# A change to a kernel

A Trainium2 kernel in Tile. Each change is traced through the code before it is run; then its result is given, and at the end why.

## The inputs

From the reference program:

~~~python
D_MODEL = 1024
BATCH = 1
SEQ = 1024
DEPTH = 1
HD = 64
QBLK = 128
A_GROUPS = 3
A_HEADS = 8
A_PATTERNS = ((128, 1), (512, 4), (2048, 16))
A_QKV_W = A_GROUPS * A_HEADS * HD
BRANCH_W = A_HEADS * HD
B_HEADS = 8
B_KV = 2
NSA_CMP_BLK = 32
NSA_CMP_STRIDE = 16
NSA_CMP_HIDDEN = 256
NSA_SEL_BLK = 64
NSA_N_SEL = 16
NSA_WINDOW = 512
C_HEADS = 8
C_KV = 2
C_WINDOW = 128
N_BRANCH = 3
DEEPNORM_ALPHA = (2 * DEPTH) ** 0.25
DEEPNORM_BETA = (8 * DEPTH) ** -0.25
LN_EPS = 1e-5
NEG = -1e30
FORCE_SCORE = 1e4
ATTN_SCALE = HD ** -0.5
IN_WIDTHS = (A_QKV_W, A_QKV_W, A_QKV_W, BRANCH_W,
             B_HEADS * HD, B_KV * HD, B_KV * HD, B_KV * HD, B_KV * HD, B_KV * HD, B_KV * HD,
             BRANCH_W, B_HEADS * 3,
             C_HEADS * HD, C_KV * HD, C_KV * HD, BRANCH_W,
             N_BRANCH * D_MODEL)
IN_COLS = sum(IN_WIDTHS)
kernel_name = "hybrid_dilated_nsa_swa_gated_deepnorm"
_drawn_inputs = setup_inputs
def setup_inputs(seed: int = 0) -> dict:
    key = jax.random.key(seed)
    ks = jax.random.split(key, 11)
    x = jax.random.normal(ks[0], (BATCH, SEQ, D_MODEL), jnp.float32)
    w_in = jax.random.normal(ks[1], (DEPTH, D_MODEL, IN_COLS), jnp.float32) * D_MODEL ** -0.5
    b_in = 0.02 * jax.random.normal(ks[2], (DEPTH, IN_COLS), jnp.float32)
    w_cmp1 = jax.random.normal(ks[3], (DEPTH, 2, NSA_CMP_BLK * HD, NSA_CMP_HIDDEN), jnp.float32) * (NSA_CMP_BLK * HD) ** -0.5
    w_cmp2 = jax.random.normal(ks[4], (DEPTH, 2, NSA_CMP_HIDDEN, HD), jnp.float32) * NSA_CMP_HIDDEN ** -0.5
    cmp_pos = 0.02 * jax.random.normal(ks[5], (DEPTH, 2, NSA_CMP_BLK, HD), jnp.float32)
    sinks = 0.5 * jax.random.normal(ks[6], (DEPTH, C_HEADS), jnp.float32)
    w_branch = jax.random.normal(ks[7], (DEPTH, N_BRANCH, BRANCH_W, D_MODEL), jnp.float32) * (BRANCH_W ** -0.5 * DEEPNORM_BETA)
    w_out = jax.random.normal(ks[8], (DEPTH, D_MODEL, D_MODEL), jnp.float32) * (D_MODEL ** -0.5 * DEEPNORM_BETA)
    ln_g = 1.0 + 0.02 * jax.random.normal(ks[9], (DEPTH, D_MODEL), jnp.float32)
    ln_b = 0.02 * jax.random.normal(ks[10], (DEPTH, D_MODEL), jnp.float32)
    return {"x": x, "w_in": w_in, "b_in": b_in, "w_cmp1": w_cmp1, "w_cmp2": w_cmp2,
            "cmp_pos": cmp_pos, "sinks": sinks, "w_branch": w_branch, "w_out": w_out,
            "ln_g": ln_g, "ln_b": ln_b}
def setup_inputs(seed=0):
    import zlib
    import numpy as np
    out = dict(_drawn_inputs(seed))
    spreads = {}
    factors = {'b_in': 8.0, 'cmp_pos': 64.0, 'sinks': 23.617, 'ln_g': 8.107, 'ln_b': 8.315}
    for name, (base, spread) in spreads.items():
        noise = np.random.default_rng([zlib.crc32(name.encode()), seed]).standard_normal(out[name].shape)
        drawn = base * np.exp(spread * noise) if base else spread * noise
        out[name] = __import__('jax').numpy.asarray(drawn.astype(out[name].dtype))
    for name, factor in factors.items():
        out[name] = (out[name] * factor).astype(out[name].dtype)
    return out
~~~

## The kernel

This version passes the check below. Parts that the changes do not touch are left out, as marked.

~~~python
from contextlib import ExitStack
import numpy as np
import concourse.bass as bass
import concourse.tile as tile
from concourse import mybir
from concourse._compat import with_exitstack
F32 = mybir.dt.float32
F32R = mybir.dt.float32r
AF = mybir.ActivationFunctionType
OP = mybir.AluOpType
PSUM = bass.MemoryType.PSUM
P = 128
S = 1024
D = 1024
KT = 8
NB = 8
BIG = 1.0e30
INIT = 3.0e38
ALPHA = 2.0 ** 0.25
EPS = 1e-5
SEL_W, CMP_W = 1024, 120
TILES = {}
# ... lines 23 to 31 left out
    TILES[_x] = _n
# ... lines 33 to 35 left out
        TILES[_x, _p] = _n
# ... lines 37 to 41 left out
NT = _n
# ... lines 43 to 46 left out
    at = dict(zip(names, np.concatenate([[0], np.cumsum(w)[:-1]])))
    cols = np.zeros((NT, P), np.int64)
    i = np.arange(P)
    for key, n in TILES.items():
        if isinstance(key, str):
            cols[n] = at[key] + i
        elif key[0] in ("aq", "ak", "av"):
# ... lines 54 to 82 left out
    rows = (p >= 31).astype(f)
    return np.concatenate([ident, rows, sel, far, cmp_, g1, g2, g0, c], axis=1)
C_ID, C_ROW, C_SEL = 0, 128, 129
C_A = C_SEL + SEL_W + P + CMP_W
C_C = C_A + 768
B_STRIP = SEL_W + P + CMP_W
NG, NH, NE, NPS = 23, 36, 4, 4
LAG_MID, LAG_BACK = 3.5, 2.0
NWOP = 9
C1, C2 = 2, 4
AHEAD, AHEAD_LAST, Y_FIRST = 2, 2, "b"
A_BR = dict(by_tile=1, wide=True)
C_BR = dict(by_tile=1)
NPR = 3
C_FIRST, B_FIRST = (2, 0), (5, 3)
A_FILL = {(0, 0): 1, (0, 2): 2, (0, 3): 3, (0, 4): 3, (0, 5): 1, (0, 6): 1, (0, 7): 1, (3, 5): 1, (3, 7): 1}
T_FILL = ((0, 1), (1, 1), (1, 1), (1, 2))
ORDER = {"c": ((0, 1, 2, 3), (4, 5, 6, 7)), "b": ((0, 1, 2, 3), (6, 7, 4, 5))}
@with_exitstack
def trunk(ctx: ExitStack, tc: tile.TileContext, xt, x, w, wg, bt, bv, bg, w1, w2, pos, sinks, wbr, wout,
          lng, lnb, const, out):
    nc = tc.nc
    a_slope = [float(2.0 ** (-8.0 * (i + 1) / 24)) for i in range(24)]
    b_slope = [float(2.0 ** -(i + 1)) for i in range(8)]
    cpool = ctx.enter_context(tc.tile_pool(name="cpool", bufs=1))
    dpsum = tc.tile_pool(name="psum", bufs=8, space=PSUM)
    psum = dpsum.__enter__()
    dram = ctx.enter_context(tc.tile_pool(name="dram", bufs=1, space=bass.MemoryType.DRAM))
    ident = cpool.tile([P, P], F32, name="ident")
    btile = cpool.tile([P, NT], F32, name="btile")
    sink = cpool.tile([P, 8], F32, name="sink")
    nsink = cpool.tile([P, 8], F32, name="nsink")
    gts = cpool.tile([P, 8, 24], F32, name="gts")
    rowm = cpool.tile([P, 1], F32, name="rowm")
    ydram, ystored = {}, {}
    hdram = {}
    def load(dst, src):
        nc.sync.dma_start(out=dst, in_=src)
    def store(dst, src):
        nc.sync.dma_start(out=dst, in_=src)
    free = {"act": 0.0, "dve": 0.0, "pool": 0.0, "now": 0.0}
    def busy(e, us):
        free[e] = max(free[e], free["now"]) + us
    def pick(**us):
        e = min(us, key=lambda k: max(free[k], free["now"]) + us[k])
        busy(e, us[e])
        return e
    def width(ap):
        return int(np.prod(ap.shape[1:])) / 1000.0
    def evac_copy(o, i):
        n = width(i)
        if pick(act=0.05 + 0.84 * n, dve=0.07 + 1.04 * n) == "act":
            nc.scalar.copy(o, i)
        else:
            nc.vector.tensor_copy(o, i)
    def high(o, i):
        n = width(i)
        if pick(act=0.1 + 0.84 * n, dve=0.07 + 0.53 * n) == "act":
            nc.scalar.copy(o, i)
        else:
            nc.vector.tensor_copy(o, i)
    def combine(op, o, a, b):
        n = width(a)
        e = nc.gpsimd if pick(dve=0.07 + 1.04 * n, pool=0.1 + 2.2 * n) == "pool" else nc.vector
        e.tensor_tensor(o, a, b, op=op)
    def split(o_hi, o_lo, i):
        high(o_hi, i)
        combine(OP.subtract, o_lo, i, o_hi.bitcast(F32))
    def mm3(ps, hi, lo, mh, ml, first, last):
        n = len(mh)
        for k in range(n):
            h, l = hi[:, k * P:(k + 1) * P], lo[:, k * P:(k + 1) * P]
            nc.tensor.matmul(ps, h, mh[k], start=(first and k == 0), stop=False, skip_group_check=True)
            nc.tensor.matmul(ps, h, ml[k], start=False, stop=False, skip_group_check=True)
            nc.tensor.matmul(ps, l, mh[k], start=False, stop=(last and k == n - 1), skip_group_check=True)
    XOPS = ("b11", "t4", "b22", "t3", "b21", "t2", "t1")
    dpool = tc.tile_pool(name="dpool", bufs=2)
    dp = dpool.__enter__()
    xh, xl = {}, {}
    for o in XOPS:
        xh[o] = [dp.tile([P, 512], F32R, name=f"xh_{o}{j}", bufs=1) for j in range(4)]
        xl[o] = [dp.tile([P, 512], F32R, name=f"xl_{o}{j}", bufs=1) for j in range(4)]
    pairs = [(("mg", 0, 0), ("mg", 0, 1)), (("mg", 0, 2), ("mg", 0, 3)), (("cq", 0), ("cq", 1)), (("cq", 2), ("cq", 3)), ("ck", "cv")]
    for p in (0, 2):
        for g in range(3):
            pairs += [((t, p, g), (t, p + 1, g)) for t in ("aq", "ak")]
# ... lines 169 to 172 left out
    for b in range(3):
        pairs += [(("mg", b, d), ("mg", b, d + 1)) for d in range(0, 8, 2) if b or d > 2]
    order = pairs[::-1]
    def weights(n1, n2):
        return dp.tile([P, 2, 1024], F32, tag="raw", name=f"w{n1}", bufs=2), n1, n2
    def wsplit(v, o, n, hi, lo, e):
        both = dp.tile([P, 2, 512], F32R, tag="wop", name=f"{o}_{n}", bufs=NWOP)
        hi[o], lo[o] = both[:, 0], both[:, 1]
        nc.scalar.copy(hi[o], v)
        e.tensor_sub(lo[o], v, hi[o].bitcast(F32))
    def w_sums(v, raw, e):
        v["a11"], v["a12"], v["a22"] = raw[:, 0, :512], raw[:, 0, 512:], raw[:, 1, 512:]
        e.tensor_add(v["s1"], raw[:, 1, :512], v["a22"])
        e.tensor_sub(v["s2"], v["s1"], v["a11"])
        e.tensor_sub(v["s4"], v["a12"], v["s2"])
        e.tensor_sub(v["s3"], v["a11"], raw[:, 1, :512])
    def xsplit(o, j, v):
        nc.scalar.copy(xh[o][j], v)
        nc.vector.tensor_sub(xl[o][j], v, xh[o][j].bitcast(F32))
    def two(tag, name, bufs):
        t_ = dp.tile([P, 2, 512], F32, tag=tag, name=name, bufs=bufs)
        return t_[:, 0], t_[:, 1]
    wgt = dp.tile([P, 4 * KT, 32], F32, tag="tm", name="wgt", bufs=3)[:, :KT]
    load(wgt, wg)
    gp = psum.tile([P, NB, 24], F32, tag="ps", name="gp")
    early = []
    def start_pair(k1, k2):
        raw, n1, n2 = weights(TILES[k1], TILES[k2])
        load(raw[:, 0], w[n1])
        u = {"raw": raw, "hi": {}, "lo": {}, "done": 0}
        u["ps"] = [psum.tile([P, 512], F32, tag="ps", name=f"de{n1}_{i}") for i in range(2)]
        for i, o in enumerate(("a11", "a12")):
            wsplit(raw[:, 0, i * 512:(i + 1) * 512], o, n1, u["hi"], u["lo"], nc.vector)
        early.append(u)
    ts = []
    def tsplits():
        j, v = ts.pop(0)
        for o in ("t2", "t1", "t3", "t4"):
            xsplit(o, j, v[o])
    for j in range(4):
        r = []
        for i in range(2):
            if 2 * j + i < 5:
                t_ = dp.tile([P, S], F32, tag="out", name=f"xr{i}{j}", bufs=5)
                load(t_, xt[j + 4 * i])
                r.append((t_[:, :512], t_[:, 512:]))
            else:
                t_ = dp.tile([P, 2, 512], F32, tag="wop", name=f"xr{i}{j}", bufs=NWOP)
# ... lines 221 to 234 left out
        nc.vector.tensor_sub(v["t1"], r[0][1], v["b11"])
        nc.vector.tensor_sub(v["t2"], v["b22"], v["t1"])
        nc.vector.tensor_sub(v["t3"], v["b22"], r[0][1])
        nc.vector.tensor_sub(v["t4"], v["b21"], v["t2"])
# ... lines 239 to 249 left out
        if j == 3:
            load(btile, bt)
            for i, (u, (k1, k2)) in enumerate(zip(early, order)):
# ... lines 253 to 256 left out
                u["ps"].append(psum.tile([P, 512], F32, tag="ps", name=f"de{TILES[k1]}_2"))
# ... lines 258 to 260 left out
    def small_setup():
        load(ident, const[:, C_ID:C_ID + P])
        load(rowm, const[:, C_ROW:C_ROW + 1])
        load(sink, sinks.to_broadcast([P, 8]))
        nc.vector.tensor_scalar(nsink, sink, -1.0, None, op0=OP.mult)
    def gates_b():
        bgb = dp.tile([P, 24], F32, tag="sel2", name="bgb", bufs=1)
        load(bgb, bg.to_broadcast([P, 24]))
        nc.vector.tensor_tensor(gts, gp, bgb[:, None, :].to_broadcast([P, 8, 24]), op=OP.add)
        nc.scalar.activation(gts, gts, AF.Tanh, scale=0.5)
        nc.vector.tensor_scalar(gts, gts, 0.5, 0.5, op0=OP.mult, op1=OP.add)
        nc.vector.tensor_scalar(gts[:, 0, 0:24:3], gts[:, 0, 0:24:3], rowm, None, op0=OP.mult)
    def stack(key, o):
        hi = [dp.tile([P, S], F32R, tag="out", name="hi", bufs=5) for s in range(2)]
        half_ = [(slice(0, 64), slice(64, 128)), (slice(64, 128), slice(0, 64))]
        if key[0] == "aq":
            def view(t):
                return t.rearrange("p (b i r) -> p b r i", b=8, r=4)
            for t, (a, b) in zip(hi, half_):
                to = t.rearrange("p (b r i) -> p b r i", b=8, r=4)
                nc.scalar.copy(to[a], view(o)[a])
                nc.vector.tensor_sub(to[b], view(o)[a], to[a].bitcast(F32))
            return hi
        if key[0] in ("bq", "cq"):
            for s, (t, (a, b)) in enumerate(zip(hi, half_)):
                c = -0.125 / b_slope[key[1] + 4 * s]
                nc.scalar.mul(t[a], o[a], c)
                nc.vector.scalar_tensor_tensor(t[b], o[a], c, t[a].bitcast(F32), op0=OP.mult, op1=OP.subtract)
            return hi
        lo = [o.bitcast(F32R), dp.tile([P, S], F32R, tag="out", name="lo", bufs=5)]
        for s in range(2):
            nc.scalar.copy(hi[s][half_[s][0]], o[half_[s][0]])
        for s in (1, 0):
            a, b = half_[s]
            nc.vector.tensor_copy(hi[s][b], hi[s][a].bitcast(F32))
            nc.vector.tensor_sub(lo[s][a], o[a], hi[s][a].bitcast(F32))
            nc.vector.tensor_copy(lo[s][b], lo[s][a].bitcast(F32))
        return hi + lo
    def early_sums(u, k1, c1):
        n1 = TILES[k1]
        u["c1"] = c1
        nc.scalar.copy(u["c1"], u["ps"][0])
        u["o1"] = dp.tile([P, S], F32, tag="out", name=f"o{n1}", bufs=5)
        nc.vector.scalar_tensor_tensor(u["o1"][:, :512], u["ps"][1], btile[:, n1:n1 + 1], u["c1"],
                                       op0=OP.add, op1=OP.add)
    def dense_pair(k1, k2, queue, u):
        n1, n2 = TILES[k1], TILES[k2]
        if u:
            raw, hi, lo = u["raw"], u["hi"], u["lo"]
        else:
            raw, hi, lo = weights(n1, n2)[0], {}, {}
            load(raw[:, 0], w[n1])
            load(raw[:, 1], w[n2])
        if k1[0] == "aq":
            nc.vector.tensor_scalar(raw, raw, -0.125, None, op0=OP.mult)
            b1, b2 = btq[:, n1:n1 + 1], btq[:, n2:n2 + 1]
        else:
            b1, b2 = btile[:, n1:n1 + 1], btile[:, n2:n2 + 1]
        v = u["v"] if u else dict(zip(("s1", "s2", "s3", "s4"), two("st", f"s12_{n1}", 2) + two("st", f"s34_{n1}", 2)))
        def split(o):
            wsplit(v[o], o, n1, hi, lo, nc.vector if u is early[0] else nc.gpsimd)
        if not u:
            v["a11"] = raw[:, 0, :512]
            split("a11")
            w_sums(v, raw, nc.vector)
        for o in ("s2", "s1", "s3", "a22") if u else ("s2", "s1", "a12", "s3", "s4", "a22"):
            split(o)
        ps = [u and i == 0 or psum.tile([P, 512], F32, tag="ps", name=f"dn{n1}_{i}") for i in range(5)]
        tm = dict(zip(("c1", "c5", "c2", "c3"), two("tm", f"c15{n1}", 3) + two("tm", f"c23{n1}", 3)))
        def prod(i, a, b, first, last):
            mm3(ps[i], hi[a], lo[a], xh[b], xl[b], first, last)
        o1 = u["o1"] if u else dp.tile([P, S], F32, tag="out", name=f"o{n1}", bufs=5)
        o2 = dp.tile([P, S], F32, tag="out", name=f"o{n2}", bufs=5)
        def half(o, h, key, src):
            r = fold(key)
            if r > 1:
                return (o.rearrange("p (r c) -> p c r", r=r)[:, h * 512 // r:(h + 1) * 512 // r],
                        src.rearrange("p (c r) -> p c r", r=r))
            return o[:, h * 512:(h + 1) * 512], src
        c1 = tm["c1"]
        if u:
            c1 = u["c1"]
# ... lines 343 to 355 left out
        if u:
            d = half(o1, 1, k1, ps[2])[0]
            nc.vector.tensor_add(d, d, half(o1, 1, k1, ps[2])[1])
        else:
            prod(0, "a12", "b21", False, True)
            d, e = half(o1, 0, k1, ps[0])
            nc.scalar.activation(d, e, AF.Identity, bias=b1, scale=1.0)
        prod(3, "s3", "t3", True, True)
        nc.vector.tensor_add(tm["c3"], ps[3], tm["c2"])
        d, e = half(o2, 1, k2, tm["c3"])
        nc.gpsimd.tensor_add(d, e, half(o2, 1, k2, tm["c5"])[1])
        if not u:
            prod(2, "s4", "b22", False, True)
            d, e = half(o1, 1, k1, ps[2])
            nc.vector.scalar_tensor_tensor(d, e, b1, half(o1, 1, k1, tm["c2"])[1], op0=OP.add, op1=OP.add)
        prod(4, "a22", "t4", True, True)
        d, e = half(o2, 0, k2, ps[4])
        nc.vector.scalar_tensor_tensor(d, e, b2, half(o2, 0, k2, tm["c3"])[1], op0=OP.add, op1=OP.add)
        for k, o in ((k1, o1), (k2, o2)):
            if k[0] in ("bq", "cq") or k in ("bsk", "bwk", "ck") or k[0] in ("aq", "ak") and k[2] == 0:
                parts = stack(k, o)
                hdram[k] = [dram.tile([P, S], F32, name=f"h{TILES[k]}_{i}") for i in range(len(parts))]
                for t_, h_ in zip(hdram[k], parts):
                    queue.dma_start(out=t_, in_=h_.bitcast(F32))
                continue
            if k in ("bsv", "bwv", "cv"):
                turning.append((k, o))
                continue
            if k[0] == "mg":
                nc.scalar.activation(o, o, AF.Tanh, scale=0.5)
            elif k[0] in ("ag", "bg", "cg"):
                t_ = dp.tile([P, S], F32, tag="out", name="gt", bufs=5)
                nc.scalar.activation(t_, o, AF.Tanh, scale=0.5)
                nc.vector.scalar_tensor_tensor(t_, t_, 1.0, o, op0=OP.add, op1=OP.mult)
                o = t_
            hdram[k] = dram.tile([P, S], F32, name=f"h{TILES[k]}")
            queue.dma_start(out=hdram[k], in_=o)
    def dense_values(g):
        ns = [TILES["av", p, g] for p in range(4)]
        raws = [weights(n, n)[0] for n in ns[::2]]
        for i, n in enumerate(ns):
            load(raws[i // 2][:, i % 2], w[n])
        bias = dp.tile([P, 2, 512], F32, tag="out", name=f"vb{g}", bufs=5)
        load(bias[:, 0], bv[g:g + 1].to_broadcast([P, 512]))
        nc.gpsimd.tensor_sub(bias[:, 1, :256], bias[:, 0, :256], bias[:, 0, 256:])
        b1, b2, b12 = [t_[:, None, :].to_broadcast([P, 2, 256]) for t_ in (
            bias[:, 0, :256], bias[:, 0, 256:], bias[:, 1, :256])]
        def big(tag, o, bufs, dt=F32):
            return dp.tile([P, 2, 512], dt, tag=tag, name=f"v{o}{g}", bufs=bufs)
        v = {"a11": raws[0][:, :, :512], "a12": raws[0][:, :, 512:], "a22": raws[1][:, :, 512:]}
        a21 = raws[1][:, :, :512]
        hi, lo = {}, {}
        def split(o):
            hi[o], lo[o] = big("wop", f"h{o}", NWOP, F32R), big("wop", f"l{o}", NWOP, F32R)
            nc.scalar.copy(hi[o], v[o])
            nc.gpsimd.tensor_sub(lo[o], v[o], hi[o].bitcast(F32))
        def prod(ps, a, b, first, last):
            for t_ in range(4):
                at = slice(t_ * P, t_ * P + P)
                to = ps[t_ // 2][:, t_ % 2 * 256:t_ % 2 * 256 + 256].rearrange("p (q d) -> p q d", q=2)
                for k in range(4):
                    c = slice(k * P, k * P + P)
                    for i, (x_, w_) in enumerate(((xh, hi), (xh, lo), (xl, hi))):
                        nc.tensor.matmul(to, x_[b][k][:, at], w_[a][:, :, c],
                                         start=(first and t_ % 2 == k == i == 0), stop=(last and k == 3 and i == 2),
                                         skip_group_check=True)
        def banks(i):
            return [psum.tile([P, 512], F32, tag="ps", name=f"vn{g}_{i}{j}") for j in range(2)]
        def flat(t_):
            return [t_[:, j].rearrange("p (t q) -> p t q", t=2) for j in range(2)]
        def block(t_):
            t_ = t_.rearrange("p q (t d) -> p t q d", t=4)
            return [t_[:, 2 * j:2 * j + 2] for j in range(2)]
        def four(t_):
            return [x_.rearrange("p t (q d) -> p t q d", q=2) for x_ in t_]
        def bank(ps):
            return [x_.rearrange("p (t q) -> p t q", t=2) for x_ in ps]
        def leave(m, c, t_):
            for q in range(2):
                k = "av", 2 * m + q, g
                if k not in hdram:
                    hdram[k] = dram.tile([S, P], F32, name=f"h{TILES[k]}")
                store(hdram[k][c * 512:(c + 1) * 512].rearrange("(t p) d -> p t d", p=P),
                      t_[:, q].rearrange("p (t d) -> p t d", d=P))
# ... lines 440 to 453 left out
        c12, c3 = big("tm", "c12", 3), big("tm", "c3", 3)
# ... lines 455 to 487 left out
        p4 = banks(4)
        prod(p4, "a22", "t4", True, True)
        o20 = big("out", "o20", 5)
        for o, i, c in zip(block(o20), four(bank(p4)), four(flat(c3))):
            nc.vector.tensor_add(o, i, c)
        leave(1, 0, o20)
    def fold(key):
        if key in ("bck", "bcv"):
            return 2
        return 4 if key[0] in ("aq", "ak") and key[2] > 0 else 1
    turning = []
    def to_tokens(k, vt):
        v = dp.tile([P, 8, P], F32, tag="out", name="vt", bufs=5)
        for h in range(2):
            tp = psum.tile([P, 4, P], F32, tag="ps", name="tv")
            for j in range(4):
                nc.tensor.transpose(tp[:, j], vt[:, (4 * h + j) * P:(4 * h + j + 1) * P], ident)
            evac_copy(v[:, 4 * h:4 * h + 4], tp)
        hdram[k] = dram.tile([P, S], F32, name=f"h{TILES[k]}")
        store(hdram[k], v.rearrange("p a b -> p (a b)"))
    small_setup()
    gates_b()
    kc = [cpool.tile([P, 64], F32R, name=f"kc{i}") for i in range(4)]
    vc = cpool.tile([P, 2, 64], F32, name="vc")
    nc.gpsimd.memset(vc, 0.0)
    btq = cpool.tile([P, NT], F32, name="btq")
    nc.vector.tensor_scalar(btq, btile, -0.125, None, op0=OP.mult)
    tsplits()
    c1 = two("tm", "c1", 3)
    for u, (k1, k2) in zip(early, order):
        early_sums(u, k1, c1[0])
        c1 = c1[1:]
    for i, (k1, k2) in enumerate(order):
# ... lines 521 to 527 left out
    def pool(name, **kw):
        pools[name] = tc.tile_pool(name=name, reuse_waits="tile", **kw)
        return pools[name].__enter__()
    def close(name):
        pools.pop(name).__exit__(None, None, None)
    psum = pool("apsum", bufs=2, space=PSUM)
    ap = pool("ab", bufs=2)
    def slot(name, dt=F32, shape=(P, 1024)):
        return ap.tile(list(shape), dt, tag="g", name=name, bufs=NG)
    def hslot(name, dt=F32, shape=(P, 512)):
        return ap.tile(list(shape), dt, tag="h", name=name, bufs=NH)
    def etile(n, name, i):
        return ap.tile([P, n], F32, tag=f"e{i}", name=name, bufs=NE)
    def small(n, tag):
        return ap.tile([P, n], F32, tag=tag, name=tag, bufs=8)
    def ps_s(shape, name):
        return psum.tile(shape, F32, tag="s", name=name, bufs=NPS)
    def ps_t(shape, name):
        return psum.tile(shape, F32, tag="tr", name=name, bufs=NPR)
    def ps_v(name):
        return psum.tile([P, 4, P], F32, tag="pv", name=name, bufs=8 - NPS - NPR)
    waiting = {"mid": [], "back": []}
    def drain(stage, left):
        q = waiting[stage]
        while q and sum(u[0] for u in q[1:]) >= left:
            u = q.pop(0)
            u[1 if stage == "mid" else 2]()
            if stage == "mid":
                waiting["back"].append(u)
                drain("back", LAG_BACK)
    def unit(us, front, mid, back):
        free["now"] += us
        front()
        waiting["mid"].append([us, mid, back])
        drain("mid", LAG_MID)
    def flush(n=0):
        while waiting["mid"] or waiting["back"]:
            q = waiting["mid" if waiting["mid"] else "back"]
            u = q.pop(0)
            if q is waiting["mid"]:
                u[1]()
                waiting["back"].append(u)
            else:
                u[2]()
            filled(n)
    def softmin(e, ps, strip, init, m, scale=1.0):
        busy("dve", 0.08 + 1.04 * width(e))
        nc.vector.tensor_tensor_reduce(e, ps, strip, scale, init, OP.add, OP.min, m)
    def expo(e, m, den):
        busy("act", 0.28 + 0.84 * width(e))
        nc.scalar.activation(e, e, AF.Exp, bias=m, scale=-1.0, accum_out=den)
    def scale_by(e, c):
        n = width(e)
        if pick(dve=0.13 + 0.53 * n, act=0.19 + 0.84 * n) == "dve":
            nc.vector.tensor_scalar(e, e, c, None, op0=OP.mult)
        else:
            nc.scalar.activation(e, e, AF.Copy, scale=c)
    def gated(key, pv, gate, cols, view=lambda t: t):
        n = cols.stop - cols.start
        h, c = divmod(cols.start, 512)
        y = hslot("y", shape=(P, n))
        busy("dve", 0.07 + 1.04 * n / 1000)
        nc.vector.tensor_mul(view(y), pv, view(gate))
        if (key, h) not in ydram:
            ydram[key, h] = dram.tile([P, 512], F32, name="y_%s%d_%d" % (*key, h))
        nc.gpsimd.dma_start(out=ydram[key, h][:, c:c + n], in_=y)
        ystored[key, h] = ystored.get((key, h), 0) + n
    def fetch_values(p, g):
        t, h = slot(f"av{p}{g}", shape=(P, 8, P)), hdram["av", p, g]
        if g:
            load(t.rearrange("p (c r) d -> p c (r d)", c=2), h.rearrange("(c p r) d -> p c (r d)", c=2, r=4))
        else:
            load(t, h.rearrange("(j p) d -> p j d", p=P))
        return t
    def fetch(key, t):
        load(t if len(t.shape) == 2 else t.rearrange("p a b -> p (a b)"), hdram[key])
        return t
    def branch_steps(br, out_tile, halves=(0, 1), ahead=AHEAD, wide=False, by_tile=0):
        bi = "abc".index(br)
        yh, yl, ws, wt = {}, {}, {}, {}
        def prepare_y(h, d):
            for p in range(4) if d == 0 else ():
                yr = hslot(f"yr{br}{p}")
                assert ystored[(br, p), h] == 512
                load(yr, ydram[(br, p), h])
                if wide:
                    both = slot(f"y{br}{p}", F32R, shape=(P, 2, 512))
                    yh[h, p], yl[h, p] = both[:, 0], both[:, 1]
                else:
                    yh[h, p], yl[h, p] = hslot(f"yh{br}{p}", F32R), hslot(f"yl{br}{p}", F32R)
                split(yh[h, p], yl[h, p], yr)
        def prepare(*hds):
            for part in (prepare_y, prepare_w) if br in Y_FIRST else (prepare_w, prepare_y):
                for h, d in hds:
                    part(h, d)
        def prepare_w(h, d):
            if h == halves[0] or not by_tile:
                raw = hslot(f"wr{br}{d}")
                ws[d] = hslot(f"wh{br}{d}", F32R), hslot(f"wl{br}{d}", F32R)
                load(raw, wbr[bi, d])
                split(*ws[d], raw)
            hi, lo = ws[d]
            th = hslot(f"th{br}{d}")
            load(th, hdram["mg", bi, d][:, h * 512:(h + 1) * 512])
            before = None
            if br != "a":
                before = hslot(f"ma{br}{d}")
                load(before, mdram[h, d])
            wt[h, d] = hi, lo, th, before
        def step(h, d):
            hi, lo, th, before = wt.pop((h, d))
            ps = psum.tile([P, 512], F32, tag="s", name="dbr", bufs=NPS)
            mm3(ps, hi, lo, [yh[h, p] for p in range(4)], [yl[h, p] for p in range(4)], True, True)
            m = hslot(f"m{br}{d}")
            busy("dve", 0.6)
            nc.vector.scalar_tensor_tensor(m, th, 1.0, ps, op0=OP.add, op1=OP.mult)
            if before is not None:
                combine(OP.add, m, m, before)
            out_tile(h, d, m)
        todo = [(h, d) for h in halves for d in range(8)]
        if by_tile:
            todo.sort(key=lambda hd: (hd[1] // by_tile, hd))
        return [(0, lambda: prepare(*todo[:ahead]))] + [
            (2.6, lambda i=i, hd=hd: (prepare(*todo[i + ahead:i + ahead + 1]), step(*hd))) for i, hd in enumerate(todo)]
    mdram = {}
    def spill(h, d, m):
        mdram[h, d] = dram.tile([P, 512], F32, name=f"m_{h}{d}")
        store(mdram[h, d], m)
    fill = []
    def filled(n=1):
        for _ in range(n):
            if fill:
                us, step = fill.pop(0)
                step()
                free["now"] += us
                for q in waiting.values():
                    if q:
                        q[-1][0] += us
    def compress_steps(which):
        w1s, d = {}, {}
        def tmp(name):
            return hslot(f"{name}{which}")
        def loads():
            h = hdram["bck" if which == 0 else "bcv"]
            d["k2"] = slot(f"k2{which}", shape=(P, 2, 512))
            for o in range(2):
                load(d["k2"][64 * o:64 * o + 64], h[:, 512 * o:512 * o + 512].rearrange("(s p) c -> p s c", s=2))
            d["pt"] = ap.tile([P, 16], F32, tag="pos", name=f"pos{which}", bufs=2)
            load(d["pt"], pos[which])
            for c in range(4):
                chunk(c)
        def chunk(c):
            w1s[c] = hslot(f"w1_{which}{c}", shape=(P, 2, 256))
            load(w1s[c], w1[which, c])
        def first(c):
            if c == 0:
                d["ph"] = ps_s([P, 256], f"ph{which}")
            if c + 4 < 8:
                chunk(c + 4)
            st = hslot("cst", shape=(P, 2, 126))
            for j in range(2):
                o = 2 * c + j
                i, to = d["k2"][:, :, o:o + 8 * 62 + 1:8], st[:, j].rearrange("p (s n) -> p s n", s=2)
                if pick(act=0.35, dve=0.25) == "act":
                    nc.scalar.activation(to, i, AF.Identity, bias=d["pt"][:, o:o + 1], scale=1.0)
                else:
                    nc.vector.tensor_scalar(to, i, d["pt"][:, o:o + 1], None, op0=OP.add)
            for j in range(2):
                nc.tensor.matmul(d["ph"][:126], st[:, j, :126], w1s[c][:, j], start=(c == 0 and j == 0),
                                 stop=(c == 7 and j == 1))
        def gelu():
            x1, x2, th = [tmp(n)[:126, :256] for n in ("cx", "cx2", "cth")]
            nc.scalar.copy(x1, d["ph"][:126])
            nc.vector.tensor_mul(x2, x1, x1)
            nc.vector.tensor_scalar(x2, x2, 0.044715, 1.0, op0=OP.mult, op1=OP.add)
            nc.vector.tensor_mul(x2, x2, x1)
            nc.scalar.activation(th, x2, AF.Tanh, scale=float(np.sqrt(2.0 / np.pi)))
            nc.vector.scalar_tensor_tensor(x1, th, 1.0, x1, op0=OP.add, op1=OP.mult)
            d["x1"] = x1
            d["wt"] = tmp("cw2")[:, :128].rearrange("p (a b) -> p a b", a=2)
            load(d["wt"], w2[which])
        def turn():
            tp = ps_t([P, 2, 126], "xtp")
            for c in range(2):
                nc.tensor.transpose(tp[:, c], d["x1"][:, c * P:(c + 1) * P], ident[:126, :126])
            d["hT"] = tmp("chT")[:, :252].rearrange("p (a b) -> p a b", a=2)
            nc.vector.tensor_copy(d["hT"], tp)
# ... lines 715 to 729 left out
        def second_v():
            hT, wt = d["hT"], d["wt"]
            po = ps_t([P, 2, 64], "pvc")
            for s in range(2):
                for c in range(2):
                    nc.tensor.matmul(po[64:127, s], hT[:, c, 63 * s:63 * s + 63], wt[:, c],
                                     start=(c == 0 and s == 0), stop=(c == 1), skip_group_check=True)
            nc.vector.tensor_scalar(vc[64:127], po[64:127], 0.5, None, op0=OP.mult)
        return [(0, loads)] + [(1.0, lambda c=c: first(c)) for c in range(8)] + [
            (0, gelu), (0.3, turn), (0.3, second_v if which else second_k)]
    def a_load(p):
        t = {g: [fetch((x, p, g), slot(f"{x}{p}{g}")) for x in ("aq", "ak")] for g in (1, 2)}
        t[0] = [a_near(p, 0)]
        for g in range(3):
            t[g].append(fetch_values(p, g))
        return t
    def a_near(p, h):
        ts = [hslot(f"a0_{p}{h}{i}") for i in range(6)]
        for t, src in zip(ts, hdram["aq", p, 0] + hdram["ak", p, 0]):
            load(t, src[:, h * 512:(h + 1) * 512])
        return [t.bitcast(F32R) for t in ts]
    def a_attention(p, t):
        strips = []
        for s in range(2):
            st = slot(f"ast{p}{s}", shape=(P, 768))
            h = 2 * p + s
            for i, g in enumerate((1, 2, 0)):
                nc.vector.tensor_scalar(st[:, 256 * i:256 * i + 256],
                                        con_a[:, 256 * i:256 * i + 256],
                                        a_slope[8 * g + h], None, op0=OP.mult)
            strips.append(st)
        u_, st = fetch(("ag", p), slot(f"ag{p}")), {}
        for b in range(NB):
            if b == 2:
                t[0].insert(1, a_near(p, 1))
            unit(1.6 + 0.1 * b, *a_unit(p, b, t, strips, u_, st))
            filled(A_FILL.get((p, b), 0))
    def a_unit(p, b, t, strips, gate, st):
        v0, (q1, k1, v1), (q2, k2, v2) = t[0][-1], t[1], t[2]
        v1, v2 = [v.rearrange("p (c r) d -> p r c d", r=4) for v in (v1, v2)]
# ... lines 770 to 831 left out
        def back():
# ... lines 833 to 843 left out
            for r in range(4):
                for i, v in enumerate((v1, v2)):
                    for c in range(nch):
                        for s in range(2):
                            nc.tensor.matmul(
                                pvn[64 * s:64 * s + 64, r], v[:, r, c, 64 * s:64 * s + 64],
                                u["pt"][s][i][:, :, c, 32 * r:32 * r + 32], start=False,
                                stop=(r == 3 and i == 1 and c == nch - 1), skip_group_check=True)
            cols = slice(512 * gb, 512 * gb + 512)
            gated(("a", p), pvn.rearrange("p r b i -> p b r i"), gate[:, cols], cols,
                  lambda t: t.rearrange("p (b i r) -> p b r i", b=4, r=4))
        return front, mid, back
    def stacked(key, s, h):
        t = hslot(f"{key[0]}{key[1]}{s}{h}")
        load(t, hdram[key][s][:, h * 512:(h + 1) * 512])
        return t.bitcast(F32R)
    def keys(key, first=None):
        n = 64 if first else 0
        ts = [slot(f"{key}{i}", shape=(P, 1024 + n)) for i in range(4)]
        for i, t in enumerate(ts):
            load(t[:, n:n + 1024], hdram[key][i])
            if first:
                nc.vector.tensor_copy(t[:, :n].bitcast(F32R), first[i])
        return [t.bitcast(F32R) for t in ts]
    def values(key):
        return fetch(key, slot(key, shape=(P, 8, P)))
    def scores(pss, qs, ks, b, c0, n):
        bl = slice(b % 4 * P, b % 4 * P + P)
        for s in range(2):
            for i in range(2):
                nc.tensor.matmul(pss[s], qs[s][:, bl], ks[2 * i + s][:, c0:c0 + n], start=(i == 0), stop=(i == 1))
    def halves(br, us, unit_of, first):
        for h in range(2):
            if (br, h) == ("b", 1):
                fill.extend(first_b)
            for pp in range(2):
                ps = (2 * pp, 2 * pp + 1)
                qs, gates = {}, {}
                for p in ps:
                    qs[p] = [stacked((br + "q", p), 0, h)]
                    gates[p] = hslot(f"{br}g{p}{h}")
                    qs[p].append(stacked((br + "q", p), 1, h))
                for p in ps:
                    load(gates[p], hdram[br + "g", p][:, h * 512:(h + 1) * 512])
                state = {}
                for j, b in enumerate(ORDER[br][h]):
                    for p in ps:
                        n, i = 16, 8 * pp + 2 * j + p % 2
                        if br == "c":
                            n, i = 32, 16 * h + i
                        if i >= first[h]:
                            filled(-(-len(fill) // (n - i)))
                        unit(us(b), *unit_of(p, b, qs[p], gates, state))
    def turned(state, b, s, c, w):
        g = c // w
        if (b, s, g) not in state:
            state[b, s, g] = (slot if w == 4 else hslot)("pt", shape=(P, w, 2, P))
        return state[b, s, g]
# ... lines 902 to 964 left out
        def mid():
            nfar = (near + far) // P
            for s in range(2):
                e1, e2 = u["e1"][s], u["e2"][s]
                units = [(e1, j * P) for j in range(b + 1)] + [(e2, j * P) for j in range(nfar)] + [(e2, tot - P)]
                for u0 in range(0, len(units), 4):
                    us = units[u0:u0 + 4]
                    tp = ps_t([P, 4, P], "btp")
                    for j, (e, k) in enumerate(us):
                        nc.tensor.transpose(tp[:, j], e[:, k:k + P], ident)
                    evac_copy(turned(state, b, s, u0, 4)[:, :len(us), p % 2], tp[:, :len(us)])
        def back():
            vs = [vse[:, j] for j in range(b + 1)]
            vs += [vwi[:, b + 1 - near // P + j] for j in range(near // P)]
            vs += [vwi[:, b - 4]] if far else []
            vs = [[v[:, :64], v[:, 64:]] for v in vs] + [[vc[:, 0], vc[:, 1]]]
            products(state, b, p, vs, 4, "b", gates)
# ... lines 982 to 1000 left out
        def mid():
            tp = ps_t([P, 2, 2, P], "ctp")
            for s in range(2):
                for j in range(nk):
                    nc.tensor.transpose(tp[:, s, j], u["e"][s][:, j * P:(j + 1) * P], ident)
            for s in range(2):
                evac_copy(turned(state, b, s, 0, 2)[:, :nk, p % 2], tp[:, s, :nk])
        def back():
            vs = [vcc[:, b + 1 - nk + j] for j in range(nk)]
            products(state, b, p, [[v[:, :64], v[:, 64:]] for v in vs], 2, "c", gates)
        return front, mid, back
    wo, ms = {}, {}
    def split_fixed(hi, lo, t):
        nc.scalar.copy(hi, t)
        nc.vector.tensor_sub(lo, t, hi.bitcast(F32))
    def out_weights(i):
        for k in range(KT):
            w, both = hslot(f"wo{k}{i}"), slot(f"wos{k}{i}", F32R, shape=(P, 2, 512))
            load(w, wout[k][:, i * 512:(i + 1) * 512])
            wo[k, i] = both[:, 0], both[:, 1]
            split_fixed(*wo[k, i], w)
            if i == 0:
                m = hslot(f"m{k}")
                load(m, mdram[0, k])
                ms[0, k] = hslot(f"mh0{k}", F32R), hslot(f"ml0{k}", F32R)
                split_fixed(*ms[0, k], m)
    def merged(h, d, m):
        ms[h, d] = hslot(f"mh{h}{d}", F32R), hslot(f"ml{h}{d}", F32R)
        split(*ms[h, d], m)
    late = []
    def block_out(b, n=(0, 0)):
        h, cm = b // 4, slice(b % 4 * P, b % 4 * P + P)
        c = slice(b * P, (b + 1) * P)
        cols = [slice(i * 512, (i + 1) * 512) for i in range(2)]
        xr, sq = etile(1024, f"xres{b}", 0), etile(1024, f"sq{b}", 0)
        load(xr, x[c, :])
        nc.scalar.mul(xr, xr, ALPHA)
        sm = small(12, "ln")
        sum0, sum1, shift, half_, q0, q1, mean, d, e, v, r, f = [sm[:, i:i + 1] for i in range(12)]
        for i, ch in enumerate(cols):
            ps = ps_s([P, 512], "do")
            for k in range(KT):
                (mh, ml), (hi, lo) = ms[h, k], wo[k, i]
                nc.tensor.matmul(ps, mh[:, cm], hi, start=(k == 0), stop=False)
                nc.tensor.matmul(ps, mh[:, cm], lo, start=False, stop=False)
                nc.tensor.matmul(ps, ml[:, cm], hi, start=False, stop=(k == KT - 1))
            nc.vector.scalar_tensor_tensor(xr[:, ch], ps, 0.25, xr[:, ch], op0=OP.mult, op1=OP.add,
                                           accum_out=(sum0, sum1)[i])
            if i == 0:
                nc.vector.tensor_scalar(shift, sum0, -2.0 / D, None, op0=OP.mult)
                nc.vector.tensor_scalar(half_, sum0, -1.0 / D, None, op0=OP.mult)
            nc.scalar.activation(sq[:, ch], xr[:, ch], AF.Square, bias=shift, scale=1.0, accum_out=(q0, q1)[i])
            if i == 0:
                nc.vector.tensor_scalar(e, q0, 0.25 / D, 0.25 * EPS, op0=OP.mult, op1=OP.add)
            filled(n[i])
        nc.vector.scalar_tensor_tensor(mean, sum1, -1.0 / D, half_, op0=OP.mult, op1=OP.add)
        nc.vector.tensor_sub(d, mean, shift)
        nc.vector.scalar_tensor_tensor(d, d, -0.25, d, op0=OP.mult, op1=OP.mult)
        nc.vector.tensor_add(e, e, d)
        nc.vector.scalar_tensor_tensor(v, q1, 0.25 / D, e, op0=OP.mult, op1=OP.add)
        nc.scalar.activation(r, v, AF.Sqrt)
        for ch in cols:
            nc.vector.scalar_tensor_tensor(sq[:, ch], xr[:, ch], mean, gb[:, ch], op0=OP.add, op1=OP.mult)
        nc.vector.reciprocal(f, r)
        nc.vector.scalar_tensor_tensor(f, v, f, r, op0=OP.mult, op1=OP.add)
        nc.vector.reciprocal(f, f)
        for ch in cols if b == NB - 1 else [slice(0, D)]:
            nc.vector.scalar_tensor_tensor(sq[:, ch], sq[:, ch], f, bb[:, ch], op0=OP.mult, op1=OP.add)
            late.append((out[c, ch], sq[:, ch]))
    def leave(n=0):
        while len(late) > n:
            store(*late.pop(0))
    con_a = slot("con_a", shape=(P, 768))
    load(con_a, const[:, C_A:C_A + 768])
    t = a_load(0)
    fill += compress_steps(0) + compress_steps(1)
    a_attention(0, t)
    con_c = ap.tile([P, 256], F32, name="con_c", bufs=1)
    load(con_c, const[:, C_C:C_C + 256])
    con_f = ap.tile([P, P + CMP_W], F32, name="con_f", bufs=1)
    load(con_f, const[:, C_SEL + SEL_W:C_SEL + B_STRIP])
    for p in range(1, 4):
        if p == 3:
            *fill[:], turn, second = fill
            first_a = branch_steps("a", spill, **A_BR)
            fill += first_a[:C1] + [turn] + first_a[C1:C2] + [second] + first_a[C2:]
        a_attention(p, a_load(p))
    kc_, vcc = keys("ck"), values("cv")
    halves("c", lambda b: 0.9, c_unit, C_FIRST)
    con_b = slot("con_b")
    load(con_b, const[:, C_SEL:C_SEL + SEL_W])
    kse, kwi = keys("bsk", kc), keys("bwk")
    vse, vwi = values("bsv"), values("bwv")
    fill += branch_steps("c", spill, **C_BR)
    first_b, last_b = branch_steps("b", spill, (0,)), branch_steps("b", merged, (1,), AHEAD_LAST, True)
    halves("b", lambda b: 0.7 + 0.35 * 2 * (min(b + 1, 5) + b + 1), b_unit, B_FIRST)
    filled(99)
    out_weights(0)
    flush()
    out_weights(1)
    gb, bb = slot("lng"), slot("lnb")
    load(gb, lng.to_broadcast([P, D]))
    load(bb, lnb.to_broadcast([P, D]))
    fill += last_b
    for b in range(4):
        block_out(b, T_FILL[b])
    filled(99)
    leave(1)
    for b in range(4, 8):
        block_out(b)
        leave(0 if b == 7 else 1)
    close("ab")
    close("apsum")
def build(arrays):
    import concourse.bacc as bacc
    nc = bacc.Bacc("TRN2", target_bir_lowering=False, num_devices=1)
    args = [nc.dram_tensor(f"in_{n}", a.shape, mybir.dt.from_np(a.dtype), kind="ExternalInput").ap()
            for n, a in arrays.items()]
    out = nc.dram_tensor("out_0", (S, D), F32, kind="ExternalOutput").ap()
    with tile.TileContext(nc, schedule_with_timeline_sim=True) as tc:
        trunk(tc, *args, out)
    return nc
# ... lines 1123 to 1149 left out
def kernel(**inputs):
    from concourse.bass_utils import run_bass_kernel_spmd
    arrays = layout(inputs)
    nc = build(arrays)
    r = run_bass_kernel_spmd(nc, [{f"in_{n}": a for n, a in arrays.items()}], core_ids=[0])
    return np.asarray(r.results[0]["out_0"]).reshape(1, S, D)
~~~

## The check

Each version is built for the chip and then run in the instruction-level simulator with its race detector on. The run must end, and the outputs must be finite and agree with the reference within bounds. A version can fail by a data race, a semaphore race, a deadlock, NaN or inf, wrong values, a read of memory that it has not written, or a refusal by the build. The simulator fills memory that was never written with NaN and refuses most reads of bytes that still belong to an earlier tile. Tile gives a tile its slot at its first write; tiles of one tag take their slots in the order in which the code first writes them, while other ready work may be reordered; a deadlock over slots is found when the kernel is built.

## Change 1, to the kernel above

~~~diff
--- before.py
+++ after.py
@@ -86,7 +86,7 @@
 C_A = C_SEL + SEL_W + P + CMP_W
 C_C = C_A + 768
 B_STRIP = SEL_W + P + CMP_W
-NG, NH, NE, NPS = 23, 36, 4, 4
+NG, NH, NE, NPS = 19, 36, 4, 4
 LAG_MID, LAG_BACK = 3.5, 2.0
 NWOP = 9
 C1, C2 = 2, 4
@@ -95,7 +95,9 @@
 C_BR = dict(by_tile=1)
 NPR = 3
 C_FIRST, B_FIRST = (2, 0), (5, 3)
-A_FILL = {(0, 0): 1, (0, 2): 2, (0, 3): 3, (0, 4): 3, (0, 5): 1, (0, 6): 1, (0, 7): 1, (3, 5): 1, (3, 7): 1}
+A_FILL = {(0, 0): 3, (0, 1): 1, (0, 2): 2, (0, 3): 3, (0, 4): 3, (0, 5): 1, (0, 6): 1, (0, 7): 2, (3, 5): 1, (3, 7): 1}
+A_FILL.update({(1 + i // 8, i % 8): 1 for i in range(14)})
+NFIRST = 3
 T_FILL = ((0, 1), (1, 1), (1, 1), (1, 2))
 ORDER = {"c": ((0, 1, 2, 3), (4, 5, 6, 7)), "b": ((0, 1, 2, 3), (6, 7, 4, 5))}
 @with_exitstack
@@ -155,10 +157,14 @@
             nc.tensor.matmul(ps, h, mh[k], start=(first and k == 0), stop=False, skip_group_check=True)
             nc.tensor.matmul(ps, h, ml[k], start=False, stop=False, skip_group_check=True)
             nc.tensor.matmul(ps, l, mh[k], start=False, stop=(last and k == n - 1), skip_group_check=True)
-    XOPS = ("b11", "t4", "b22", "t3", "b21", "t2", "t1")
+    XOPS = ("b11", "b22", "t3", "b21", "t2", "t1")
+    kept = tc.tile_pool(name="kept", bufs=1, side="right")
+    kpool = kept.__enter__()
     dpool = tc.tile_pool(name="dpool", bufs=2)
     dp = dpool.__enter__()
     xh, xl = {}, {}
+    xh["t4"] = [kpool.tile([P, 512], F32R, name=f"xh_t4{j}", bufs=1) for j in range(4)]
+    xl["t4"] = [kpool.tile([P, 512], F32R, name=f"xl_t4{j}", bufs=1) for j in range(4)]
     for o in XOPS:
         xh[o] = [dp.tile([P, 512], F32R, name=f"xh_{o}{j}", bufs=1) for j in range(4)]
         xl[o] = [dp.tile([P, 512], F32R, name=f"xl_{o}{j}", bufs=1) for j in range(4)]
@@ -323,8 +329,14 @@
             v["a11"] = raw[:, 0, :512]
             split("a11")
             w_sums(v, raw, nc.vector)
+        put_off = not u and (k1[0] == "mg" or k1[0] in ("bg", "cg"))
         for o in ("s2", "s1", "s3", "a22") if u else ("s2", "s1", "a12", "s3", "s4", "a22"):
-            split(o)
+            if o != "a22" or not put_off:
+                split(o)
+            elif False:
+                ready[k2] = [kstrip(f"l{x}{n2}", 512, F32R) for x in "hl"]
+                nc.scalar.copy(ready[k2][0], v["a22"])
+                nc.gpsimd.tensor_sub(ready[k2][1], v["a22"], ready[k2][0].bitcast(F32))
         ps = [u and i == 0 or psum.tile([P, 512], F32, tag="ps", name=f"dn{n1}_{i}") for i in range(5)]
         tm = dict(zip(("c1", "c5", "c2", "c3"), two("tm", f"c15{n1}", 3) + two("tm", f"c23{n1}", 3)))
         def prod(i, a, b, first, last):
@@ -368,9 +380,13 @@
             prod(2, "s4", "b22", False, True)
             d, e = half(o1, 1, k1, ps[2])
             nc.vector.scalar_tensor_tensor(d, e, b1, half(o1, 1, k1, tm["c2"])[1], op0=OP.add, op1=OP.add)
-        prod(4, "a22", "t4", True, True)
-        d, e = half(o2, 0, k2, ps[4])
-        nc.vector.scalar_tensor_tensor(d, e, b2, half(o2, 0, k2, tm["c3"])[1], op0=OP.add, op1=OP.add)
+        if put_off:
+            later[k2] = dram.tile([P, 512], F32, name=f"l{n2}")
+            queue.dma_start(out=later[k2], in_=tm["c3"])
+        else:
+            prod(4, "a22", "t4", True, True)
+            d, e = half(o2, 0, k2, ps[4])
+            nc.vector.scalar_tensor_tensor(d, e, b2, half(o2, 0, k2, tm["c3"])[1], op0=OP.add, op1=OP.add)
         for k, o in ((k1, o1), (k2, o2)):
             if k[0] in ("bq", "cq") or k in ("bsk", "bwk", "ck") or k[0] in ("aq", "ak") and k[2] == 0:
                 parts = stack(k, o)
@@ -381,15 +397,17 @@
             if k in ("bsv", "bwv", "cv"):
                 turning.append((k, o))
                 continue
+            at = slice(512 if k in later else 0, S)
+            o = o[:, at]
             if k[0] == "mg":
                 nc.scalar.activation(o, o, AF.Tanh, scale=0.5)
             elif k[0] in ("ag", "bg", "cg"):
-                t_ = dp.tile([P, S], F32, tag="out", name="gt", bufs=5)
+                t_ = dp.tile([P, S], F32, tag="out", name="gt", bufs=5)[:, at]
                 nc.scalar.activation(t_, o, AF.Tanh, scale=0.5)
                 nc.vector.scalar_tensor_tensor(t_, t_, 1.0, o, op0=OP.add, op1=OP.mult)
                 o = t_
             hdram[k] = dram.tile([P, S], F32, name=f"h{TILES[k]}")
-            queue.dma_start(out=hdram[k], in_=o)
+            queue.dma_start(out=hdram[k][:, at], in_=o)
     def dense_values(g):
         ns = [TILES["av", p, g] for p in range(4)]
         raws = [weights(n, n)[0] for n in ns[::2]]
@@ -496,6 +514,9 @@
             return 2
         return 4 if key[0] in ("aq", "ak") and key[2] > 0 else 1
     turning = []
+    later, ready = {}, {}
+    def kstrip(name, n, dt=F32):
+        return kpool.tile([P, n], dt, tag="ks", name=name, bufs=4)
     def to_tokens(k, vt):
         v = dp.tile([P, 8, P], F32, tag="out", name="vt", bufs=5)
         for h in range(2):
@@ -663,6 +684,49 @@
                 for q in waiting.values():
                     if q:
                         q[-1][0] += us
+    def late_steps():
+        keys_ = sorted(later, key=lambda k: (k not in ready, k[0] != "mg" or k[1] > 0, k[0] == "mg", k[1:]))
+        parts = {}
+        def prepare(k):
+            n = TILES[k]
+            c = hslot(f"lc{n}")
+            load(c, later[k])
+            if k in ready:
+                parts[k] = *ready[k], c
+                return
+            raw, hi, lo = hslot(f"lr{n}"), hslot(f"lh{n}", F32R), hslot(f"ll{n}", F32R)
+            load(raw, w[n][:, 512:])
+            nc.scalar.copy(hi, raw)
+            busy("act", 0.6)
+            nc.gpsimd.tensor_sub(lo, raw, hi.bitcast(F32))
+            parts[k] = hi, lo, c
+        def step(k):
+            hi, lo, c = parts.pop(k)
+            ps = ps_s([P, 512], "dl")
+            mm3(ps, hi, lo, xh["t4"], xl["t4"], True, True)
+            n = TILES[k]
+            busy("dve", 0.6)
+            busy("act", 0.6)
+            nc.vector.scalar_tensor_tensor(c, ps, btile[:, n:n + 1], c, op0=OP.add, op1=OP.add)
+            t_ = c
+            if k[0] == "mg":
+                nc.scalar.activation(c, c, AF.Tanh, scale=0.5)
+            else:
+                t_ = hslot(f"lt{n}")
+                nc.scalar.activation(t_, c, AF.Tanh, scale=0.5)
+                busy("dve", 0.6)
+                nc.vector.scalar_tensor_tensor(t_, t_, 1.0, c, op0=OP.add, op1=OP.mult)
+            store(hdram[k][:, :512], t_)
+        def both(i):
+            if i + 1 < len(keys_) and i + 1 > len(ready):
+                prepare(keys_[i + 1])
+            step(keys_[i])
+        def begin():
+            for k in keys_[:len(ready)]:
+                prepare(k)
+        steps = [(2.7, lambda i=i: both(i)) for i in range(len(keys_))]
+        n = len(ready)
+        return [(0, begin)] + steps[:n] + [(0, lambda: prepare(keys_[n]))] + steps[n:]
     def compress_steps(which):
         w1s, d = {}, {}
         def tmp(name):
@@ -737,9 +801,10 @@
             nc.vector.tensor_scalar(vc[64:127], po[64:127], 0.5, None, op0=OP.mult)
         return [(0, loads)] + [(1.0, lambda c=c: first(c)) for c in range(8)] + [
             (0, gelu), (0.3, turn), (0.3, second_v if which else second_k)]
-    def a_load(p):
+    def a_load(p, also=lambda: None):
         t = {g: [fetch((x, p, g), slot(f"{x}{p}{g}")) for x in ("aq", "ak")] for g in (1, 2)}
         t[0] = [a_near(p, 0)]
+        also()
         for g in range(3):
             t[g].append(fetch_values(p, g))
         return t
@@ -751,7 +816,7 @@
     def a_attention(p, t):
         strips = []
         for s in range(2):
-            st = slot(f"ast{p}{s}", shape=(P, 768))
+            st = kstrip(f"ast{p}{s}", 768) if p else slot(f"ast{p}{s}", shape=(P, 768))
             h = 2 * p + s
             for i, g in enumerate((1, 2, 0)):
                 nc.vector.tensor_scalar(st[:, 256 * i:256 * i + 256],
@@ -859,7 +924,7 @@
         return t.bitcast(F32R)
     def keys(key, first=None):
         n = 64 if first else 0
-        ts = [slot(f"{key}{i}", shape=(P, 1024 + n)) for i in range(4)]
+        ts = [slot(f"{key}{i}", shape=(P,1024+n)) for i in range(4)]
         for i, t in enumerate(ts):
             load(t[:, n:n + 1024], hdram[key][i])
             if first:
@@ -1073,7 +1138,8 @@
     con_a = slot("con_a", shape=(P, 768))
     load(con_a, const[:, C_A:C_A + 768])
     t = a_load(0)
-    fill += compress_steps(0) + compress_steps(1)
+    late_ = late_steps()
+    fill += late_[:NFIRST] + compress_steps(0) + late_[NFIRST:] + compress_steps(1)
     a_attention(0, t)
     con_c = ap.tile([P, 256], F32, name="con_c", bufs=1)
     load(con_c, const[:, C_C:C_C + 256])
@@ -1111,9 +1177,10 @@
         leave(0 if b == 7 else 1)
     close("ab")
     close("apsum")
+    kept.__exit__(None, None, None)
 def build(arrays):
     import concourse.bacc as bacc
-    nc = bacc.Bacc("TRN2", target_bir_lowering=False, num_devices=1)
+    nc = bacc.Bacc("TRN2", target_bir_lowering=False, num_devices=1, dynamic_dma_scratch_size=4096)
     args = [nc.dram_tensor(f"in_{n}", a.shape, mybir.dt.from_np(a.dtype), kind="ExternalInput").ap()
             for n, a in arrays.items()]
     out = nc.dram_tensor("out_0", (S, D), F32, kind="ExternalOutput").ap()
~~~

### Trace

1. The diff in order.
 - `NG` goes from 23 to 19, which is the `bufs` of tag `g`. `A_FILL` grows and `NFIRST = 3` is new.
 - The `xh`/`xl` "t4" tiles move to a right-side pool `kept`.
 - `dense_pair` skips the a22 split and product when `put_off`. It stores `tm["c3"]` in `later[k2]` and writes only columns 512: of `hdram[k2]`.
 - `kstrip` is new (tag `ks`, 4 bufs, at most 3072 B each).
 - `late_steps` is new. It uses h slots, an `s` bank, `w[n][:, 512:]` and `hdram[k][:, :512]`.
 - `a_load` gains `also`. The A strips for p > 0 move from tag `g` to `ks`. `keys` changes spacing only.
 - The fill list gains the late steps, `kept` is closed last, and the DMA scratch is set to 4096.

2. Space in the dense phase. Does it still fit?
 - The "t4" move is neutral: 8 × 2048 = 16384 B on either side. The `ks` tag adds 4 × 3072 = 12288 B.
 - `dpool`: six operands 98304, raw 16384, wop 36864, tm 12288, out 20480, st 8192, sel2 96, which is 192608 B.
 - `cpool` with 88 tiles of columns: 512 + 352 + 32 + 32 + 768 + 32 + 1024 + 512 + 352 = 3616 B.
 - Before: 192608 + 16384 + 3616 = 212608, against about 212,800 of the 229376 − 16384. After: 224896, against about 225,100 of the 229376 − 4096. The margin is about 200 B both times, so it fits. The Trainium skill's SBUF page gives the 224 KiB and the 16 KiB carveout used here.

3. Space in the second phase. A `g` slot is 1088 × 4 = 4352 B (from `keys("bsk", kc)`). Four fewer free 17408 B, while `kept` adds 16384 + 12288 = 28672 B. The growth is 11264 B against 12288 B of scratch released, so it fits if the old one did.

4. Values of the put-off quadrant. The old code formed `ps[4] + b2 + c3` from a22 and t4, where a22 is `raw[:, 1, 512:]`, loaded from `w[n2]`. The late step loads `w[n][:, 512:]` and `later[k]`, multiplies with `xh["t4"]`, then adds `btile[:, n:n + 1]` and `c`. `fold` is 1 for mg, bg and cg, and b2 is `btile` for them. The same number results. The tanh forms match too: mg in place, bg/cg as `(t + 1) * o`.

5. Are columns 0:512 of `hdram["mg", ...]` written before use?
 - With n late keys the list has `begin`, one prepare and n steps. `ready` is empty because of `elif False`, so `both(i)` prepares i + 1 and every pop finds its entry.
 - The new `A_FILL` sums to 16 for p = 0 and 14 for p = 1, 2, so 30 steps. Lines 169 to 172, which make the bg/cg pairs, are left out. About 14 late keys would give 16 + 24 = 40 entries, leaving 10, all from `compress_steps(1)`. `turn, second` are the last two whatever the count.
 - `first_a` is appended after the remaining fill, and `halves("c", ...)` loads its gates after p = 3. On that count the late stores come first, and Tile tracks the DRAM tiles.

6. Operands of the new instructions. `gpsimd.tensor_sub(lo, raw, hi.bitcast(F32))` touches SBUF only, so the PSUM ban on that engine is not met. The PSUM read is on VectorE with one PSUM tensor. The matmul writes 512 fp32, one bank, with `start` only at k == 0. These are legal.

7. Tag `g` with 19 slots in branch A. What must be held together? At `a_load(3)`: con_a 1, the three values and the gate of p = 2, and p = 3's seven tiles plus gate, so 13, and k2 of `compress_steps(1)` makes 14. The transposed tiles come from the left-out body of `a_unit`, so their count is not settled here. The p = 0 strips are read last in fronts already emitted and do not pin anything.

8. Tag `g` in branch B. Resident: con_b 1, kse 4, kwi 4, vse 1, vwi 1 = 11. For b = 7, `units` holds 8 + 5 + 1 = 14 entries, so u0 = 0, 4, 8, 12 gives 4 tiles per s, 8 in all. 11 + 8 = 19, exactly `NG`. The earlier b's tiles can be released by their own backs, which need no later `g` tile, so this closes with nothing to spare on the printed lines.

9. Tag `g` in the final phase. How many are held there?
 - `out_weights(0)` makes `slot(f"wos{k}{i}", F32R, ...)` for k = 0..7: 8 tiles. `out_weights(1)` makes 8 more: 16. `gb, bb = slot("lng"), slot("lnb")`: 18.
 - `last_b` is `branch_steps("b", merged, (1,), AHEAD_LAST, True)`, so `wide` is True. Its `prepare_y(1, 0)` makes `both = slot(f"y{br}{p}", F32R, ...)` for p = 0..3: 4 more, 22 in total. The old 23 covered that.

10. Can any of the 18 be released before the four y tiles are written?
 - `block_out(b)` for b = 0..7 reads `wo[k, i]` for all k and both i, and reads `gb` and `bb`. The last reader of every one is `block_out(7)`.
 - `block_out(4)` onwards reads `ms[1, k]`. Those are made by `merged(1, d, m)` from `step(1, d)`, whose `mm3` takes `[yh[h, p] for p in range(4)]`, all four y tiles.
 - First writes follow code order: wos00..wos71 and lng, lnb take 18 slots, yb0 takes the 19th, and yb1 finds none. yb1 waits for a release by `block_out(7)`, which waits for `ms[1, k]`, which waits for yb1. Blocks 0 to 3 can run with `ms[0, k]` but free none of the 18.

11. Does reordering or another pool break this cycle? The dependencies are data ones and the first writes of one tag follow code order, so no order of ready work helps. The diff moves only the A strips out of tag `g`. The y and wos tiles still use `slot`, and the con, key and value tiles of branch B are not even counted in the 22.

12. Weighing. Steps 2 to 6 close on space, values and legality; step 7 stays partly unseen; step 8 is exact. Step 10 is a cycle on every schedule: 22 tiles held together over 19 slots. It should be found while the kernel is built, before any value is computed. The forecast is a deadlock over the `g` slots.

Verdict before the run: it deadlocks (chance of passing: 4 in 100).

### Result

The version deadlocked.

~~~text
DeadlockException: Deadlock detected!
Tile yb1_15272 (needed by I-15273, InstTensorCopy from kernel.py::143) is waiting for a slot of tag 'g' of pool 'ab' (bufs=19); all of that tag's slots are held by lnb_15200, lng_15199, wos00_15006, wos01_15160, wos10_15017, wos11_15165, wos20_15028, wos21_15170, wos30_15039, wos31_15175, wos40_15050, wos41_15180, wos50_15061, wos51_15185, wos60_15072, wos61_15190, wos70_15083, wos71_15195, yb0_15267.
If the tiles on a line above must be live at the same time, raise bufs= for their tag or give some of them another tag.
  line 1220, in kernel: nc = build(arrays)
  line 1187, in build: with tile.TileContext(nc, schedule_with_timeline_sim=True) as tc:
~~~

## Trying a fix

Step 10 found this cycle: the message's 19 holders are 16 `wos` tiles, `lng`, `lnb` and `yb0`, and `yb1` waits. `NG` = 19 set it off. The repair can hold the branch-b y tiles elsewhere; the eight 2048-byte t4 places in `kept` are idle by then.

~~~diff
--- before.py
+++ after.py
@@ -164,6 +164,6 @@
     dp = dpool.__enter__()
     xh, xl = {}, {}
-    xh["t4"] = [kpool.tile([P, 512], F32R, name=f"xh_t4{j}", bufs=1) for j in range(4)]
-    xl["t4"] = [kpool.tile([P, 512], F32R, name=f"xl_t4{j}", bufs=1) for j in range(4)]
+    xh["t4"] = [kpool.tile([P, 512], F32R, tag="t4", name=f"xh_t4{j}", bufs=8) for j in range(4)]
+    xl["t4"] = [kpool.tile([P, 512], F32R, tag="t4", name=f"xl_t4{j}", bufs=8) for j in range(4)]
     for o in XOPS:
         xh[o] = [dp.tile([P, 512], F32R, name=f"xh_{o}{j}", bufs=1) for j in range(4)]
@@ -632,5 +632,8 @@
                 assert ystored[(br, p), h] == 512
                 load(yr, ydram[(br, p), h])
-                if wide:
+                if wide == "kept":
+                    yh[h, p], yl[h, p] = [kpool.tile([P, 512], F32R, tag="t4", name=f"y{x_}{br}{p}", bufs=8)
+                                          for x_ in "hl"]
+                elif wide:
                     both = slot(f"y{br}{p}", F32R, shape=(P, 2, 512))
                     yh[h, p], yl[h, p] = both[:, 0], both[:, 1]
@@ -1159,5 +1162,5 @@
     vse, vwi = values("bsv"), values("bwv")
     fill += branch_steps("c", spill, **C_BR)
-    first_b, last_b = branch_steps("b", spill, (0,)), branch_steps("b", merged, (1,), AHEAD_LAST, True)
+    first_b, last_b = branch_steps("b", spill, (0,)), branch_steps("b", merged, (1,), AHEAD_LAST, "kept")
     halves("b", lambda b: 0.7 + 0.35 * 2 * (min(b + 1, 5) + b + 1), b_unit, B_FIRST)
     filled(99)
~~~

Tag `g` then holds 16 + 2 = 18 tiles in the last phase, under 19. Tag `t4` keeps 8 × 2048 = 16384 bytes, so no space total grows, and its eight y tiles need only the late steps to have ended, which they do before the fill of branch b. The count of tag `h` is unchanged. What remains open is a fault in the late steps or left-out lines that the deadlock hid. Passing is likely. Chance of passing: 85 in 100.

The patched version passed the check.

The check passed, so steps 4 and 5 hold for its inputs too; the patched version was not run on a chip. The patch cures the fault: the last phase holds 18 tiles of tag `g` under `NG` = 19. The whole change stays. Its price is that the y tiles of `last_b` can be written only once the t4 operands are no longer read; those of `first_b` stay in tag `h`. Branch a's wide y tiles stay in `g`, and the pass asks for no mending there.

## Why change 1 failed

Tiles that data dependences and the code order of first writes hold live together need as many `bufs` in their tag; no order of ready work replaces a missing slot. The rule comes from those dependences, from that order and from the build's account of what was held. `NG` = 23 protected these lines before the change, with one slot over the 22. The change moved only the A strips out of `g`, which frees nothing in the last phase.

On a chip. The build stops while the instructions are being ordered, so no program exists and nothing reaches a chip.

The trace in hindsight. The real cause was reached, and steps 9 and 10 decided it. The patched version left `NG` at 19 and moved only the branch-b y tiles of the last phase, and it passed, which bears that count out. Step 5 used a pair count from left-out lines, step 7 left the tiles of `a_unit` open, and step 8 took its near width from left-out lines of `b_unit`. The pass settles what they left open for the slots of `g` and for the late stores. It also shows that the space of steps 2 and 3 suffices and that the values of step 4 agree with the reference on the check's inputs.

To carry over. When a pool tag's `bufs` is cut because some of its tiles moved elsewhere, count the tiles live together in every later phase that uses the tag, here the output weights, `lng`, `lnb` and the wide y tiles, and not only in the phase the moved tiles left.
